# A change to a kernel

A Trainium2 kernel in raw Bass. Each change is traced through the code before it is run; then its result is given, and at the end why.

## The inputs

From the reference program:

~~~python
D_MODEL = 1024
BATCH = 1
SEQ = 1024
DEPTH = 1
MIX_WIDTH = 512
N_BRANCH = 4
MLA_HEADS = 8
QK_NOPE = 64
QK_ROPE = 32
V_HEAD = 64
Q_LORA = 384
KV_LORA = 256
ROPE_THETA = 10000.0
Q_BLOCK = 128
POOL_WINDOWS = (2, 4, 8, 16)
POOL_GROUP = MIX_WIDTH // 4
SSD_HEADS = 8
SSD_HEADDIM = 64
SSD_GROUPS = 2
SSD_STATE = 64
SSD_CHUNK = 128
CONV_WIDTH = 4
SSD_XBC = SSD_HEADS * SSD_HEADDIM + 2 * SSD_GROUPS * SSD_STATE
LRU_BLOCKS = 8
LRU_BLOCK = MIX_WIDTH // LRU_BLOCKS
LRU_C = 8.0
D_FF = 4 * D_MODEL
PLE_DIM = 256
EPS = 1e-6
SPLIT_SIZES = (Q_LORA, KV_LORA, QK_ROPE,
               MIX_WIDTH,
               MIX_WIDTH, SSD_XBC, SSD_HEADS,
               MIX_WIDTH, MIX_WIDTH,
               N_BRANCH * D_MODEL)
IN_COLS = sum(SPLIT_SIZES)
GRID_W = 64
CTX_LEN = 256
CHUNK = 64
GLA_HEADS = 4
GLA_DK = 64
GLA_DV = 128
GLA_GATE_RANK = 16
GLA_GATE_TAU = 16.0
RET_HEADS = 4
RET_DK = 128
RET_DV = 128
RET_GAMMA_EXP0 = 5
ROPE_BASE = 10000.0
N_EXPERTS = 16
EXPERT_FF = 1408
def setup_inputs(seed=0):
    out = dict(first_inputs(seed))
    for name, value in second_inputs(seed + 1).items():
        if name != "x":
            out[name + "_2"] = value
    return out
def setup_inputs(seed=0):
    import zlib
    import numpy as np
    out = dict(_drawn_inputs(seed))
    spreads = {}
    factors = {'q_norm': 8.0,
     'kv_norm': 8.0,
     'ssd_conv_b': 7.222,
     'lru_conv_b': 3.253,
     'lru_b_a': 64.0,
     'lru_b_i': 64.0,
     'g_ple': 7.845,
     'norm1_w_2': 4.745,
     'gla_gate_b_2': 5.283,
     'gla_norm_w_2': 8.0,
     'ret_norm_w_2': 8.0,
     'norm2_w_2': 6.914}
    for name, (base, spread) in spreads.items():
        noise = np.random.default_rng([zlib.crc32(name.encode()), seed]).standard_normal(out[name].shape)
        drawn = base * np.exp(spread * noise) if base else spread * noise
        out[name] = jnp.asarray(drawn.astype(out[name].dtype))
    for name, factor in factors.items():
        out[name] = (out[name] * factor).astype(out[name].dtype)
    return out
~~~

## The kernel

This version passes the check below. Parts that the changes do not touch are left out, as marked.

~~~python
from contextlib import ExitStack
import numpy as np
import concourse.bass as bass
from concourse import mybir
F32 = mybir.dt.float32
F32R = mybir.dt.float32r
I32 = mybir.dt.int32
U32 = mybir.dt.uint32
ALU = mybir.AluOpType
AF = mybir.ActivationFunctionType
AX = mybir.AxisListType
EPS = 1e-6
T = 1024
# ... lines 14 to 20 left out
def offsets(table):
    out, at = {}, 0
# ... lines 23 to 31 left out
        self.at, self.holder, self.strict = {}, {}, False
# ... lines 33 to 36 left out
    def bank(self, b, *event):
        was = self.holder.get(b, ("none",))
        self.holder[b] = event
        return self(*was)
class Sem:
    def __init__(self, count, sem, by):
        self.count, self.sem, self.by, self.n, self.total = count, sem, by, 0, by
    def up(self, *event):
        self.n += self.by
        if event:
            self.count.at[event] = (self.sem, self.n)
        return self.sem, self.by
# ... lines 49 to 55 left out
    def wait_ge(self, sem, value):
        return self
    def then_inc(self, sem, by):
        return self
# ... lines 60 to 67 left out
        self.gen, self.at, self.u = gen, at, 0
    def fill(self, n, *point, least=0):
        for _ in range(n):
# ... lines 71 to 73 left out
        self.at[point] = self.u
# ... lines 75 to 77 left out
        self.at[point] = 10 ** 6
# ... lines 79 to 81 left out
        self.at[point] = self.u
class Follow:
    def __init__(self, gen, at):
        self.gen, self.at, self.u = gen, at, 0
# ... lines 86 to 90 left out
def program(nc, I, out):
    ctx = ExitStack()
    on = Count()
# ... lines 94 to 100 left out
    def sb(name, n, dt=F32, c=ctx, p=128):
        base[name] = nc.sbuf_base
        return c.enter_context(nc.sbuf_tensor(name, [p, n], dt))[:, :]
    def scratch(name, shape):
        return nc.dram_tensor(name, shape, F32, kind="Internal").ap()
# ... lines 106 to 119 left out
    bank = [ctx.enter_context(nc.psum_tensor(f"bank{i}", [128, 512], F32))[:, :] for i in range(8)]
# ... lines 121 to 127 left out
    def half(h):
        return slice(h * 512, h * 512 + 512)
# ... lines 130 to 134 left out
    WH, WL = sb("WH", 2048, F32R), sb("WL", 2048, F32R)
    WR = sb("WR", 3 * 1024)
    stg = sb("stg", 2048)
    res = sb("res", 8 * T)
    aq2 = sb("aq2", 2 * T)
    acq, ac2 = aq2[:, 0:T], aq2[:, T:2 * T]
    md = sb("md", 96)
    mod = md.rearrange("p (m s) -> p m s", s=2)
    cs_ = sb("cs_", 24)
    cf = sb("cf", 16)
    sb("XH_pad", 8, c=c1)
    XH, XL = sb("XH", 8 * T, F32R, c1), sb("XL", 8 * T, F32R, c1)
    first = on.first = sem("first").sem
    def xc(j):
        return res[:, j * T:(j + 1) * T]
    def xs(size, hi=None, lo=None, off=0):
        hi, lo = (XH, XL) if hi is None else (hi, lo)
        return lambda k, a, b: (hi[:, off + k * size + a:off + k * size + b], lo[:, off + k * size + a:off + k * size + b])
    tiles = [(I["w_in"][m], 8) for m in range(60)]
    tiles += [(I["w_branch"][m], 4) for m in range(32)] + [(I["w_out"][m], 8) for m in range(8)]
# ... lines 155 to 161 stand in the diff
    N_OUT, N_FF, N_PLE, N_OUT2 = 92, 100, 196, N_IN2 + 29
    NT = len(tiles)
    w_raw = [dma_sem(f"w_raw{i}") for i in range(3)]
    w_hi, w_lo, w_used = sem("w_hi"), sem("w_lo"), sem("w_used")
    def w_load(e, n):
        if n >= NT:
            return
        src, K = tiles[n]
        if n >= 3:
            e.wait_ge(*on("w_lo", n - 3))
        e.dma_start(WR[:, n % 3 * 1024:n % 3 * 1024 + K * 128], src).then_inc(*w_raw[n % 3].up("w_raw", n))
    def w_split_hi(e, n):
        if n >= NT:
            return
        m = tiles[n][1] * 128
        raw, hi = WR[:, n % 3 * 1024:n % 3 * 1024 + m], WH[:, n % 2 * 1024:n % 2 * 1024 + m]
        if n >= 2:
            e.wait_ge(*on("w_used", n - 2))
        e.wait_ge(*on("w_raw", n))
        e.activation(hi, raw, AF.Copy).then_inc(*w_hi.up("w_hi", n))
    def w_split_lo(e, n):
        if n >= NT:
            return
        m = tiles[n][1] * 128
        raw, hi = WR[:, n % 3 * 1024:n % 3 * 1024 + m], WH[:, n % 2 * 1024:n % 2 * 1024 + m]
        e.wait_ge(*on("w_hi", n))
        e.tensor_tensor(WL[:, n % 2 * 1024:n % 2 * 1024 + m], raw, hi.bitcast(F32), ALU.subtract).then_inc(
            *w_lo.up("w_lo", n))
    def gemm_steps(e, n, x, a, b, bk, last, at_k=None):
        K, j = tiles[n][1], n % 2 * 1024
        e.wait_ge(*on("w_lo", n))
        for k in range(K):
            whi, wlo = (w[:, j + k * 128:j + k * 128 + 128] for w in (WH, WL))
            xhi, xlo = x(k, a, b)
# ... lines 196 to 202 left out
        mm.then_inc(*w_used.up("gemm", n, a))
        if last:
            on.at["w_used", n] = on.at["gemm", n, a]
    def gemm(*args):
        for _ in gemm_steps(*args):
            pass
# ... lines 209 to 214 left out
    def rstd_act(e, r, D, n, banks, key):
# ... lines 216 to 218 left out
        for h in range(0, n, 512):
            b, m = banks[h // 512], min(512, n - h)
            e.wait_ge(*on(*key, "sum", h // 512))
            e.activation(r[:, h:h + m], bank[b][:, 0:m], AF.Ln, scale=1.0 / D, bias=cn("eps")).then_inc(
                *act_norm.up(*key, "mean", h // 512))
        for h in range(0, n, 512):
            m = min(512, n - h)
            e.wait_ge(*on(*key, "mean", h // 512))
            e.activation(r[:, h:h + m], r[:, h:h + m], AF.Exp, scale=-0.5).then_inc(
# ... lines 228 to 240 left out
    def first_sp(e):
        e.dma_start(par, I["par"]).then_inc(*d_par.up())
        e.dma_start(con, I["con"][:, 0:NCON1]).then_inc(*d_par.up("par"))
        for j in range(4):
            e.dma_start(res[:, 2 * j * T:(2 * j + 2) * T].rearrange("p (a t) -> p a t", a=2),
                        I["xT"][2 * j:2 * j + 2].rearrange("a p t -> p a t")).then_inc(*d_x[j].up("x", j))
        for n in range(3):
            w_load(e, n)
    def first_pe(e):
        e.wait_ge(*on("par"))
        e.wait_ge(*on("a0.sum", 7))
        rstd_pe(e, acq, T, (0, 1), ("a0",))
    def first_act(e):
        for j in range(8):
            e.wait_ge(*on("x", j // 2))
            if j > 2:
                e.wait_ge(*on("a0.sum", j - 2))
# ... lines 258 to 263 left out
        for h in range(2):
            for j in range(8):
                e.wait_ge(*on("a0.x", h, j))
                o = j * T + h * 512
                e.activation(XH[:, o:o + 512], xc(j)[:, half(h)], AF.Copy).then_inc(*a0_act.up("a0.hi", h, j))
        e.wait_ge(*on("par"))
        e.activation(cf, pr("cc", 0, 16), AF.Tanh, scale=0.5).then_inc(*a0_act.up("a0.cf"))
    def first_dve(e):
        for j in range(1, 8):
# ... lines 273 to 275 left out
            e.tensor_tensor(acq, acq, sq[:, j % 2 * T:j % 2 * T + T], ALU.add).then_inc(*a0_dve.up("a0.sum", j))
# ... lines 277 to 318 left out
    def inproj_act(e):
        for m in range(60):
            for h in range(2):
                if h == 0 or m >= 28:
                    e.wait_ge(*on("gemm", m, h * 512))
# ... lines 324 to 330 left out
    def inproj_dve(e):
        for m in range(60):
            for h in range(2):
                if h == 1 and m < 28:
                    e.wait_ge(*on("gemm", m, 512))
# ... lines 336 to 392 left out
    def attention_sp(e, st):
        join(e, "first")
        e.dma_start(posr[0:1, :], I["positions"]).then_inc(*d_mla[2].up("mla.pos_in"))
        e.dma_start(uqr, I["w_uq"][:, 1536:3072]).then_inc(*d_mla[0].up("mla.uqr"))
        e.dma_start(vw, I["w_ukv"][:, 1024:2048]).then_inc(*d_mla[1].up("mla.vw"))
        e.dma_start(uq, I["w_uq"][:, 0:1536]).then_inc(*d_mla[3].up())
        e.dma_start(ukv, I["w_ukv"][:, 0:1024]).then_inc(*d_mla[3].up("mla.uq"))
# ... lines 400 to 415 left out
    def attention_pe(e, st):
# ... lines 417 to 423 left out
        for s, key in enumerate(("q", "kv")):
            e.wait_ge(*on("mla.sum", s))
# ... lines 426 to 514 left out
    def attention_act(e, st):
# ... lines 516 to 518 left out
        e.activation(cosT, tB, AF.Sin, scale=0.5).then_inc(*mla_act.up("mla.trig"))
# ... lines 520 to 531 left out
        for tc in range(8):
            e.wait_ge(*on("mla.vp", tc))
            e.activation(vN[:, tc * 512:tc * 512 + 512], bank[B_S[tc % 2][0]][:, :], AF.Copy).then_inc(
# ... lines 535 to 537 left out
        for a in range(2):
            e.activation(k_[a][64:96, :], kr[64:96, :], AF.Copy).then_inc(*mla_act.up())
        attention_proj_act(e, 0, 1)
        st.upto("mla.proj", 0)
        for i in range(4):
            attention_exp_act(e, i, 0)
            attention_exp_act(e, i, 1)
            for u in range(16):
# ... lines 546 to 550 left out
                for k0 in range(0, qb + 1, 4):
# ... lines 552 to 555 left out
                    e.activation(PT[:, a * 2048:a * 2048 + 2048].rearrange("p (k q) -> p k q", k=8)[
                                     :, k0:k0 + kn, ql * 128:ql * 128 + 128],
                                 bank[B_T][:, 0:kn * 128].rearrange("p (k q) -> p k q", q=128), AF.Copy).then_inc(
# ... lines 559 to 565 left out
    def attention_proj_act(e, i, n):
        dst = (q_, k_)[n]
        for h in range(2):
            b = B_S[n][h]
            e.wait_ge(*on("mla.proj", i, n, h))
            e.activation(dst[0][0:64, half(h)], bank[b][0:64, :], AF.Copy).then_inc(*mla_act.up())
            e.activation(dst[1][0:64, half(h)], bank[b][64:128, :], AF.Copy).then_inc(
# ... lines 573 to 578 left out
        for a in range(2):
            hh = 2 * i + a
            e.activation(q_[a][64:96, :], rp[32 * (hh % 4):32 * (hh % 4) + 32, hh // 4 * T:(hh // 4 + 1) * T],
                         AF.Copy).then_inc(*mla_act.up())
    def attention_exp_act(e, i, u):
# ... lines 584 to 590 left out
        for h, k, m in spans((qb + 1) * 128):
            e.activation(Pm[:, u % 2 * T + h:u % 2 * T + h + m], bank[B_S[u % 2][k]][:, 0:m], AF.Exp,
                         bias=mst[:, c4 + 2:c4 + 3], scale=SC, accum_out=mst[:, c4 + 3 + k:c4 + 4 + k]).then_inc(
# ... lines 594 to 596 left out
        V = mla_dve
# ... lines 598 to 664 left out
        for _ in steps:
            pass
    def attention_scale_dve(e, i, u):
        V = mla_dve
# ... lines 669 to 685 left out
        V = mla_dve
# ... lines 687 to 703 left out
        e.activation(t1, t1, AF.Exp, scale=-1.0).then_inc(*A.up(*key, "exp"))
# ... lines 705 to 729 left out
        for _ in log1p_steps(*args):
# ... lines 731 to 802 left out
    def ssd_pe_(e, st):
# ... lines 804 to 847 left out
        for p_ in range(4):
# ... lines 849 to 856 left out
            for i in range(2):
                e.wait_ge(*on("ssd.L", 2 * p_ + i))
# ... lines 859 to 891 left out
        V = ssd_dve
# ... lines 893 to 906 left out
    def ssd_act_(e, st):
        A = ssd_act
# ... lines 909 to 916 left out
        for n, j in enumerate(CONV):
            e.wait_ge(*on("ssd.conv", n))
            e.activation(Eb, xb[:, j * T:(j + 1) * T], AF.Tanh).then_inc(*A.up("ssd.tanh", n))
            st.upto("ssd.conv", n)
        for cc in range(8):
            e.wait_ge(*on("ssd.bmT", cc))
            e.activation(bmN[:, cc * 128:cc * 128 + 128], bank[6 + cc % 2][:, 0:128], AF.Copy).then_inc(
# ... lines 924 to 940 left out
        for j in range(4):
            e.wait_ge(*on("ssd.z_in", j))
            e.wait_ge(*(on("ssd.z", j - 1) if j else on("ssd.skip", 3, 1)))
            e.activation(Lb[:, 0:T], CB[:, j % 2 * T:j % 2 * T + T], AF.Tanh, scale=0.5).then_inc(*A.up("ssd.zt", j))
# ... lines 945 to 961 left out
    def ssd_dve_(e, st):
        V = ssd_dve
# ... lines 964 to 974 left out
        for n, j in enumerate(CONV):
# ... lines 976 to 979 left out
            e.wait_ge(*on("ssd.tanh", n))
# ... lines 981 to 1031 left out
    def ssd_pre_dve(e, h):
        V = ssd_dve
# ... lines 1034 to 1048 left out
        e.tensor_tensor(Lh, Lh, CB[:, g * T:(g + 1) * T], ALU.mult).then_inc(*V.up("ssd.L", h))
# ... lines 1050 to 1084 left out
    def lru_pe_(e, st):
        e.wait_ge(*on("lru.w"))
        for j in range(4):
            st.fill(18, "lru.gate", j)
            e.wait_ge(*on("lru.conv", j))
            for s in range(2):
                for k in range(2):
                    b = B_S[s][k]
                    e.wait_ge(*on.bank(b, "lru.tanh", j, s, k))
# ... lines 1094 to 1100 left out
    def lru_act_(e, st):
        A = lru_act
# ... lines 1103 to 1106 left out
        for j in range(4):
            st.upto("lru.gate", j)
            for s, dst in enumerate((lt1, lt2)):
                for k in range(2):
# ... lines 1111 to 1113 left out
                    e.activation(dst[:, half(k)], bank[B_S[s][k]][:, :], AF.Tanh, scale=0.5,
                                 bias=hb[:, 4 * s + j:4 * s + j + 1]).then_inc(*A.up("lru.tanh", j, s, k))
            e.wait_ge(*on("lru.la", j))
            e.activation(tj(av, j), lt1, AF.Exp).then_inc(*A.up())
            e.activation(tj(mv, j), lt1, AF.Tanh, scale=-1.0).then_inc(*A.up("lru.am", j))
# ... lines 1119 to 1123 left out
        for j in range(4):
# ... lines 1125 to 1129 left out
            e.activation(lt1, lt1, AF.Tanh, scale=0.7978845608028654).then_inc(*A.up("lru.gt", j))
        st.upto("lru", "end")
    def lru_dve_(e, st):
        V = lru_dve
# ... lines 1134 to 1144 left out
        for j in range(4):
# ... lines 1146 to 1150 left out
            e.wait_ge(*on("lru.tanh", j, 1, 1))
# ... lines 1152 to 1187 left out
    def pool_first_sp(e):
        e.dma_start(wp, I["w_pool"]).then_inc(*d_pl[2].up("pl.w"))
# ... lines 1190 to 1213 left out
    def pool_act(e, st):
        for g in range(4):
            st.upto("pool", g)
            for k in range(2):
# ... lines 1218 to 1220 left out
                e.activation(tj(yo, g % 2)[:, half(k)], bank[B_S[g % 2][k]][:, :], AF.Copy,
                             scale=pr("pool_scale", g)).then_inc(*pl_act.up("pl.y", g, k))
    def pool_dve(e, st):
        V = pl_dve
# ... lines 1225 to 1236 left out
            d = ptmp[:, n * 1040:(n + 1) * 1040]
            e.wait_ge(*V.now)
            e.tensor_tensor(d[:, 16:32], cur[:, 16:32], cn("icnt", 16 * g, 16 * g + 16), ALU.mult).then_inc(*V.up())
            e.wait_ge(*V.now)
            e.tensor_tensor(d[:, 16:32], d[:, 16:32], rw[:, 16:32], ALU.subtract).then_inc(*V.up())
            e.scalar_tensor_tensor(d[:, 32:], cur[:, 32:], 1.0 / (2 << g), rw[:, 32:], ALU.mult, ALU.subtract).then_inc(
                *V.up("pl.d", g))
    c2 = ExitStack()
    yr, gr, mrg = sb("yr", 4 * T, c=c2), sb("gr", 3 * T, c=c2), sb("mrg", 8 * T, c=c2)
    c2.close()
    c2 = ExitStack()
    YH, YL = sb("YH", 8 * T, F32R, c2), sb("YL", 8 * T, F32R, c2)
    c2.close()
# ... lines 1250 to 1256 stand in the diff
    pl2_act, pl2_dve, pl2_pool = sem("act_ple"), sem("dve_ple"), sem("pool_ple")
    d_gate = [dma_sem(f"gate{i}") for i in range(3)]
    d_yin = [dma_sem(f"y_in{i}") for i in range(4)]
    d_xin = [dma_sem(f"x_in{i}") for i in range(2)]
    d_ada = [dma_sem(f"ada{i}") for i in range(2)]
    d_p = dma_sem("p_in")
    def q_slot(i):
        return stg[:, i % 4 * 512:i % 4 * 512 + 512]
    def f_slot(i):
        return stg[:, i % 2 * 512:i % 2 * 512 + 512]
    rN = stg[:, T:2 * T]
    def y_ready(e, b):
        for s in ((d_y[0],), d_yp, (d_y[2],), (d_y[3],))[b]:
# ... lines 1270 to 1278 left out
    def branch_sp(e):
# ... lines 1280 to 1294 left out
        for m in range(8):
            for h in range(2):
                if m:
                    e.wait_ge(*on("wo.ev", m - 1, h))
                e.dma_start(ac2[:, half(h)], I["xT"][m][:, half(h)]).then_inc(*d_xin[h].up("wo.x", m, h))
# ... lines 1300 to 1305 left out
    def branch_pe(e):
        for n in range(32):
            b, m = divmod(n, 8)
            off = b % 2 * 4 * T
            for h in range(2):
                bk = (2 * n + h) % 8
                e.wait_ge(*on.bank(bk, "br.ev", n, h))
                gemm(e, 60 + n, xs(T, off=off), h * 512, h * 512 + 512, bk, h == 1,
                     (lambda k: e.wait_ge(*on("br.ylo", 4 * b + k))) if m + h == 0 else None)
        for m in range(8):
            for h in range(2):
                bk = (2 * m + h) % 8
                e.wait_ge(*on.bank(bk, "wo.ev", m, h))
                gemm(e, N_OUT + m, xs(T), h * 512, h * 512 + 512, bk, h == 1,
                     (lambda k: e.wait_ge(*on("wo.lo", h, k))) if m == 0 else None)
    def branch_y_act(e, b, j):
# ... lines 1322 to 1324 left out
        if b > 1:
            e.wait_ge(*on("w_used", 60 + 8 * (b - 2) + 7))
        e.activation(XH[:, o:o + T], tj(yr, n % 4), AF.Copy).then_inc(*br_act.up("br.yhi", n))
    def branch_act(e):
# ... lines 1329 to 1338 left out
        for h in range(2):
            for j in range(8):
                o = j * T + h * 512
                e.wait_ge(*on("br.acc", 24 + j, h))
                e.wait_ge(*on("w_used", 91))
                e.activation(XH[:, o:o + 512], mrg[:, o:o + 512], AF.Copy).then_inc(*br_act.up("wo.hi", h, j))
# ... lines 1345 to 1350 left out
    def next_hi(e, A, key, nxt, gain, m, h):
        o = m * T + h * 512
        e.wait_ge(*on(key + ".res", m, h))
        e.activation(YH[:, o:o + 512], xc(m)[:, half(h)], AF.Copy, scale=pr(gain, m)).then_inc(*A.up(nxt + ".hi", h, m))
# ... lines 1355 to 1359 left out
    def sum_sq_act(e, A, key, m, h):
        q = 2 * m + h
        e.wait_ge(*on(key + ".res", m, h))
        if m:
            if q >= 6:
                e.wait_ge(*on(key + ".q_free", q - 4))
            e.activation(q_slot(q), xc(m)[:, half(h)], AF.Square).then_inc(*A.up(key + ".sq", m, h))
        else:
            e.activation(acq[:, half(h)], xc(m)[:, half(h)], AF.Square).then_inc(*A.up(key + ".sq", m, h))
    def branch_dve(e):
        V = br_dve
# ... lines 1371 to 1380 left out
        for n in range(32):
# ... lines 1382 to 1386 left out
            for h in range(2):
                bk = (2 * n + h) % 8
                dst = mrg[:, m * T + h * 512:m * T + h * 512 + 512]
                e.wait_ge(*on("gemm", 60 + n, h * 512))
                e.wait_ge(*on("br.g", n))
                e.scalar_tensor_tensor(g_[:, half(h)] if b else dst, g_[:, half(h)], 1.0, bank[bk][:, :], ALU.add,
                                       ALU.mult).then_inc(*V.up("br.ev", n, h))
# ... lines 1394 to 1406 left out
        for m in range(8):
            for h in range(2):
                e.wait_ge(*on("gemm", N_OUT + m, h * 512))
                e.wait_ge(*on("wo.x", m, h))
                e.scalar_tensor_tensor(xc(m)[:, half(h)], bank[(2 * m + h) % 8][:, :], 0.5, ac2[:, half(h)],
                                       ALU.mult, ALU.add).then_inc(*V.up("wo.ev", m, h))
# ... lines 1413 to 1418 left out
    def sum_sq_dve(e, V, key, m, h, lag=1):
        q = 2 * m + h - lag
        if 2 <= q < 16:
            e.wait_ge(*on(key + ".sq", q // 2, q % 2))
            a = acq[:, half(q % 2)]
            e.tensor_tensor(a, a, q_slot(q), ALU.add).then_inc(*V.up(key + ".q_free", q))
# ... lines 1425 to 1436 left out
    def norm_pe(e, key):
        e.wait_ge(*on(key[0] + ".sum"))
        rstd_pe(e, acq, T, (6, 7), (key[1],))
# ... lines 1440 to 1443 left out
    NORM_FF, NORM_PLE = ("wo", "ff"), ("ff", "ple")
# ... lines 1445 to 1457 left out
    def ada_load(e, m, i):
        if m:
            e.wait_ge(*on("ada.ev", m - 1, i))
        e.dma_start((ac2, acq)[i], I["w_ada"][m]).then_inc(*d_ada[i].up("ada", m, i))
    def ff_pe_(e):
        for t, (f, two, m) in enumerate(FF):
            if t == 1:
                for i in range(2):
                    for h in range(2):
                        e.wait_ge(*on("ada.diag", i))
                        e.wait_ge(*on.bank(4 + 2 * i + h, "ada.ev", 47, i))
# ... lines 1469 to 1476 left out
            for h in range(2):
                bk = (2 * t + h) % 4
                e.wait_ge(*on.bank(bk, "ff.ev", t, h))
# ... lines 1480 to 1483 left out
    def ff_act_(e):
        A = ff_act
        rstd_act(e, rN, 1024, T, (6, 7), ("ff",))
        def hi(i):
# ... lines 1488 to 1490 left out
            if f >= 2 and i % 8 == 0:
                e.wait_ge(*on("w_used", N_FF + FF.index((f - 2, 1, 7))))
            e.activation(XH[:, o:o + 512], f_slot(i), AF.Copy).then_inc(*A.up("ff.fhi", i))
        for t, (f, two, m) in enumerate(FF):
            for h in range(2):
                if not two:
                    i = f * 8 + 2 * m + h
                    e.wait_ge(*on("ff.ev", t, h))
# ... lines 1499 to 1504 left out
    def ff_dve_(e):
        V = ff_dve
# ... lines 1507 to 1512 left out
        for t, (f, two, m) in enumerate(FF):
            if t == 0:
                e.wait_ge(*on("a0.cv"))
                e.wait_ge(*on("ff", "sum", 1))
# ... lines 1517 to 1521 left out
            if a is not None:
                for i in range(2):
                    raw, to = (ac2, acq)[i], mod[:, a, i:i + 1]
                    e.wait_ge(*on("ada", a, i))
                    for h in range(2):
# ... lines 1527 to 1529 left out
                        e.tensor_tensor_reduce(raw[:, half(h)], raw[:, half(h)], bank[4 + 2 * i + h][:, :], 1.0,
                                               to if h else pr("b_ada", a), ALU.mult, ALU.add, to).then_inc(
                            *V.up("ada.ev", a, i))
            for h in range(2):
                if not two:
                    i = f * 8 + 2 * m + h
                    e.wait_ge(*on("gemm", N_FF + t, h * 512))
# ... lines 1537 to 1539 left out
                    e.scalar_tensor_tensor(f_slot(i), bank[(2 * t + h) % 4][:, :], 0.0, rN[:, half(h)], ALU.max,
                                           ALU.mult).then_inc(*V.up("ff.ev", t, h))
# ... lines 1542 to 1545 left out
                else:
                    rs = xc(m)[:, half(h)]
                    e.wait_ge(*on("gemm", N_FF + t, h * 512))
                    e.tensor_tensor(rs, rs, bank[(2 * t + h) % 4][:, :], ALU.add).then_inc(*V.up("ff.ev", t, h))
                    if f == 7:
                        on.at["ff.res", m, h] = V.now
                        sum_sq_dve(e, V, "ff", m, h)
                        next_lo(e, V, "ple", "g_ple", m, h)
        sum_sq_dve(e, V, "ff", 8, 0)
        e.wait_ge(*V.now)
        for q in range(2):
            e.scalar_tensor_tensor(cs_[:, q * 8:q * 8 + 8], mod[:, 8:16, q], 1.0, pr("norm1", 0, 8), ALU.add,
                                   ALU.mult).then_inc(*V.up("cs"))
    def ff_pool_(e):
        for t in range(96):
            w_split_lo(e, N_FF + t + 2)
# ... lines 1562 to 1581 stand in the diff
        join(e, "ff")
# ... lines 1583 to 1593 stand in the diff
                if m:
                    if i > 2:
                        e.wait_ge(*on("ple.add", i - 1, 0))
                    e.activation(zs[:, half(0)], xc(m)[:, half(h)], AF.Square).then_inc(*A.up("ple.sq", i, 0))
                    if i > 2:
                        e.wait_ge(*on("ple.add", i - 1, 1))
                    e.activation(zs[:, half(1)], xc(m)[:, half(h)], AF.Square, scale=pr("g_final", m)).then_inc(
                        *A.up("ple.sq", i, 1))
                else:
# ... lines 1603 to 1609 stand in the diff
            e.wait_ge(*on("ple.phi", h))
            e.tensor_tensor(PL[:, half(h)], pT[:, half(h)], PH[:, half(h)].bitcast(F32), ALU.subtract).then_inc(
                *V.up("ple.plo", h))
        def add(i):
            if i >= 2:
                for k, a in enumerate((acq, ac2)):
# ... lines 1616 to 1643 stand in the diff
    con2[0] = sb("con2", NCON - NCON1, c=c1)
    XH2, XL2 = sb("XH2", 8 * S, F32R, cX), sb("XL2", 8 * S, F32R, cX)
    hb_, cx = sb("hb_", 2 * T, c=c2), sb("cx", 8 * 256, c=c2)
    rc_, rr_, gc = sb("rc_", 768, c=c2), sb("rr_", T, c=c2), sb("gc", 8, c=c2)
    c2.close()
    f_pe, f_act, f_dve = sem("pe_fin"), sem("act_fin"), sem("dve_fin")
    d_con2, d_cx = dma_sem("con2"), dma_sem("cx")
    d_v = [dma_sem(f"v_out{i}") for i in range(2)]
    d_xb = [dma_sem(f"xb_out{i}") for i in range(4)]
    in2_at = {}
    i2_act, i2_dve = sem("act_in2"), sem("dve_in2")
    SEG = [[(0, 512), (512, 1024)] + ([(1024, 1280)] if m < 7 or 13 <= m < 21 else []) for m in order2]
    IN2_UNITS = [(n, k) for n in range(29) for k in range(len(SEG[n]))]
# ... lines 1657 to 1659 left out
    def upto_v(*ms):
        return sum(len(s) for s in SEG[:1 + max(1, *(order2.index(m) for m in ms))])
    def in2_pe(e):
        for u, (n, s) in enumerate(IN2_UNITS):
# ... lines 1664 to 1668 left out
            for _ in gemm_steps(e, N_IN2 + n, xs(S, XH2, XL2), a, b, in2_bank(n, s), s == len(SEG[n]) - 1, at_k):
                yield u
            yield u + 1
    def in2_act(e):
        for n, s in IN2_UNITS:
            a, b = SEG[n][s]
            if s != 1:
                e.wait_ge(*on("gemm", N_IN2 + n, a))
                if n >= 2:
                    e.wait_ge(*on("v", order2[n - 2]))
                e.activation(stg2[:, n % 2 * S + a:n % 2 * S + b], bank[in2_bank(n, s)][:, 0:b - a], AF.Copy).then_inc(
# ... lines 1680 to 1683 left out
    def in2_dve(e):
        for n, s in IN2_UNITS:
            a, b = SEG[n][s]
            if s == 1:
                e.wait_ge(*on("gemm", N_IN2 + n, a))
# ... lines 1689 to 1708 left out
    def fin_sp(e, st):
        join(e, "ple")
        e.dma_start(con2[0], I["con"][:, NCON1:]).then_inc(*d_con2.up("con2"))
        e.dma_start(cx, I["ctxT"]).then_inc(*d_cx.up("cx"))
# ... lines 1713 to 1722 left out
    def fin_pe(e, st):
        e.wait_ge(*on("ple.sum"))
# ... lines 1725 to 1731 left out
        e.wait_ge(*on("cx.sum"))
# ... lines 1733 to 1739 left out
    def fin_act(e, st):
        A = f_act
# ... lines 1742 to 1744 left out
        for h in range(2):
            e.wait_ge(*on("fin", "sum", h))
            e.activation(acq[:, half(h)], bank[6 + h][:, :], AF.Ln, scale=1.0 / 1024, bias=cn("eps")).then_inc(
# ... lines 1748 to 1751 left out
        for h in range(2):
            e.wait_ge(*on("fin.ln", h))
            e.activation(rr_[:, half(h)], rr_[:, half(h)], AF.Exp, scale=-0.5).then_inc(*A.up("fin.rstd2", h))
        for i in range(16):
# ... lines 1756 to 1764 left out
            if i in (13, 14):
                e.wait_ge(*on("fin", "mean", i - 13))
                e.activation(acq[:, half(i - 13)], acq[:, half(i - 13)], AF.Exp, scale=-0.5).then_inc(
# ... lines 1768 to 1771 left out
        for j in range(8):
            st.upto("cx", j)
            e.wait_ge(*on("cx.x", j))
            e.activation(XH2[:, j * S + T:j * S + S], cx[:, j * 256:(j + 1) * 256], AF.Copy).then_inc(*A.up("cx.hi", j))
        for j in range(8):
            st.upto("xb", j)
    def fin_dve(e, st):
        V = f_dve
# ... lines 1780 to 1813 left out
        e.tensor_tensor(rc_[:, 0:256], rc_[:, 0:256], stg2[:, 1024:1280], ALU.add).then_inc(*V.up("cx.sum"))
# ... lines 1815 to 1851 left out
    def gla_sp(e, st):
# ... lines 1853 to 1855 left out
        e.dma_start(ggw[0:32, :], I["gla_gw"]).then_inc(*d_gla[0].up("gla.w"))
# ... lines 1857 to 1920 left out
    def turn_act(e, A, dst, key):
        for c0, n in G10:
            e.wait_ge(*on(*key, "T", c0))
            e.activation(dst[:, c0 * 128:(c0 + n) * 128], bank[6 + c0 // 4 % 2][:, 0:n * 128], AF.Copy).then_inc(
# ... lines 1925 to 2011 left out
    def gla_act_(e, st):
        A = gla_act
        join(e, "fin")
        for rc in range(2):
# ... lines 2016 to 2021 left out
            for a in range(2):
                for c0, n in G10:
                    e.wait_ge(*on("gla.vT", rc, a, c0))
                    e.activation(gvN.rearrange("p (c x) -> p c x", c=10)[:, c0:c0 + n, a * 128:a * 128 + 128],
                                 v3(bank[6 + c0 // 4 % 2][:, 0:n * 128]), AF.Copy).then_inc(*A.up("gla.vN", rc, a, c0))
            for q in (2, 3):
                st.upto("gla.v", rc, q)
            for d in range(2):
# ... lines 2030 to 2039 left out
                e.activation(gke, gke, AF.Exp, scale=-1.0).then_inc(*A.up())
# ... lines 2041 to 2046 left out
                e.activation(gke, gke, AF.Exp, scale=-1.0).then_inc(*A.up("gla.kexp", rc, d))
# ... lines 2048 to 2051 left out
                for c0, n in G10:
                    e.wait_ge(*on("gla.keT", rc, d, c0))
                    e.activation(gkeN[:, c0 * 128:(c0 + n) * 128], bank[6 + c0 // 4 % 2][:, 0:n * 128],
                                 AF.Copy).then_inc(*A.up("gla.keN", rc, d, c0))
# ... lines 2056 to 2062 left out
                e.activation(gkp, gkp, AF.Exp, scale=-1.0).then_inc(*A.up("gla.kpexp", rc, d))
# ... lines 2064 to 2070 left out
            for a in range(2):
# ... lines 2072 to 2080 left out
                e.activation(gqe, gz[a], AF.Tanh, scale=0.5).then_inc(*A.up("gla.gt", h))
                st.upto("gla.out", h)
    def gla_dve_(e, st):
        V = gla_dve
# ... lines 2085 to 2348 left out
        A = ret_act
# ... lines 2350 to 2377 left out
    def ret_tables_act(e, h):
# ... lines 2379 to 2384 left out
        for d, pos in enumerate(("posf", "posb")):
            e.activation(Dm[:, 256 + d * 128:384 + d * 128], cn(pos), AF.Exp,
                         scale=lg[:, 4 * d + h:4 * d + h + 1]).then_inc(*ret_act.up("ret.pos", h, d))
# ... lines 2388 to 2395 left out
    def ret_k_act(e, h):
        keN = rmem[h % 2]["keN"]
        e.wait_ge(*on("ret.lcs"))
        for c0, n in G10:
            e.wait_ge(*on("ret.kT", h, "T", c0))
            b = bank[ret_turn_bank(h, c0)]
            for d in range(2):
# ... lines 2403 to 2406 left out
                else:
                    for i in range(2):
                        e.activation(keN[d][:, (8 + i) * 128:(9 + i) * 128], b[:, i * 128:i * 128 + 128], AF.Identity,
                                     scale=far if i == d else near).then_inc(*ret_act.up("ret.kT", h, "N", c0))
# ... lines 2411 to 2433 left out
        V, M = ret_dve, rmem[h % 2]
# ... lines 2435 to 2443 left out
        V = ret_dve
# ... lines 2445 to 2520 left out
        V, Ss = ret_dve, rmem[h % 2]["Ss"]
# ... lines 2522 to 2543 left out
        V, M = ret_dve, rmem[h % 2]
# ... lines 2545 to 2550 left out
    c1, c2 = ExitStack(), ExitStack()
# ... lines 2552 to 2604 left out
    def out2_pe(e):
# ... lines 2606 to 2609 left out
        for m in range(8):
            for h in range(2):
                bk = (2 * m + h) % 8
# ... lines 2613 to 2652 left out
    def out2_act(e):
        A = o2_act
# ... lines 2655 to 2672 left out
        e.activation(rs8, rs8, AF.Exp, scale=-0.5).then_inc(*A.up("out2.r8"))
# ... lines 2674 to 2676 left out
        for s in range(2):
            if s:
                for j in range(8):
                    e.wait_ge(*on("out2.x", j))
                    e.activation(tj(h2, j), tj(h2, j), AF.Identity, bias=mod[:, 24 + j, 0:1],
                                 scale=cs_[:, 16 + j:17 + j]).then_inc(*A.up("out2.h", j))
# ... lines 2683 to 2690 left out
    def out2_dve(e):
        V = o2_dve
# ... lines 2693 to 2714 left out
        for m in range(8):
            for h in range(2):
# ... lines 2717 to 2719 left out
                e.scalar_tensor_tensor(rs, bank[(2 * m + h) % 8][:, :], mod[:, 16 + m, 0:1], rs, ALU.mult,
                                       ALU.add).then_inc(*V.up("out2.ev", m, h))
# ... lines 2722 to 2724 left out
        e.wait_ge(*on("w_lo", NT - 1))
# ... lines 2726 to 2796 left out
    def e_hi(e, n):
# ... lines 2798 to 2800 left out
        e.activation(eh(n), ER[n % NR], AF.Copy).then_inc(*x_act.up("e.hi", n))
# ... lines 2802 to 2811 left out
    def experts_sp(e):
# ... lines 2813 to 2816 left out
        e.dma_start(fnw, I["fnorm"].broadcast_to([128, 1024])).then_inc(*d_fnw.up("fnw"))
# ... lines 2818 to 2846 left out
        lo = EL[n % NR]
# ... lines 2848 to 2860 left out
        lo = EL[n % NR]
# ... lines 2862 to 2895 left out
    def turn_x_act(e, x):
        for q in range(2):
# ... lines 2898 to 2901 left out
            e.activation(XEH[:, o:o + 512], bank[6 + q][:, :], AF.Copy).then_inc(*x_act.up("x.hi", x, q))
    def turn_h_act(e, x, q):
# ... lines 2904 to 2907 left out
        e.activation(HH[:, cols], bank[4 + q % 2][:, 0:n], AF.Copy).then_inc(*x_act.up("h.hi", x, q))
    def experts_act(e):
        A = x_act
# ... lines 2911 to 2917 left out
        for n, (x, kind, q) in enumerate(pieces):
# ... lines 2919 to 2924 left out
            if kind == 1:
# ... lines 2926 to 2928 left out
                e.activation(hN[:, q * QW:q * QW + QW], bank[2 * (q % 2)][:, 0:QW], AF.Tanh, scale=0.5).then_inc(
# ... lines 2930 to 2932 left out
        for g in range(2):
# ... lines 2934 to 2942 left out
            e.activation(s4, s4, AF.Ln, scale=1.0 / 1024, bias=cn("eps")).then_inc(*A.up())
            e.wait_ge(*A.now)
            e.activation(s4, s4, AF.Exp, scale=-0.5).then_inc(*A.up("f.rstd", g))
# ... lines 2946 to 2964 left out
        V = x_dve
# ... lines 2966 to 3094 left out
        for _ in inproj_pool(e):
# ... lines 3096 to 3099 left out
        for _ in in2_pool(e):
# ... lines 3101 to 3128 left out
    on.holder = {}
    on.strict = True
    block = ctx.enter_context(nc.Block())
    @block.tensor
    def _(e):
        pe_program(e)
    @block.scalar
    def _(e):
        act_program(e)
    @block.vector
    def _(e):
        dve_program(e)
    @block.gpsimd
    def _(e):
        pool_program(e)
    @block.sync
    def _(e):
# ... lines 3146 to 3150 left out
def layout(x, **A):
    L = {}
    f = np.float32
    ar = np.arange
    L["xT"] = np.ascontiguousarray(x[0].T.reshape(8, 128, 1024))
# ... lines 3156 to 3164 left out
    tile = lambda w: np.ascontiguousarray(
        w.reshape(w.shape[0] // 128, 128, w.shape[1] // 128, 128).transpose(2, 1, 0, 3)).reshape(
            w.shape[1] // 128, 128, -1)
    L["w_in"] = tile(w)
    uq = A["w_uq"][0].reshape(384, 8, 96)
    uq = np.concatenate([uq[:, :, :64].reshape(384, 512), uq[:, :, 64:].reshape(384, 256),
                         uq[:, :, 64:][:, :, sw].reshape(384, 256)], 1)
    L["w_uq"] = np.ascontiguousarray(tile(uq).transpose(1, 0, 2)).reshape(128, 8 * 384)
    ukv = A["w_ukv"][0].reshape(256, 8, 128)
    kn = tile(np.ascontiguousarray(ukv[:, :, :64]).reshape(256, 512)).transpose(1, 0, 2).reshape(128, 1024)
    vv = np.ascontiguousarray(ukv[:, :, 64:]).reshape(2, 128, 512).transpose(1, 0, 2).reshape(128, 1024)
    L["w_ukv"] = np.concatenate([kn, vv], 1)
    wl = np.zeros((2, 4, 128, 128), f)
    for s, n in enumerate(("lru_w_a", "lru_w_i")):
        for b in range(8):
            o = (b % 2) * 64
            wl[s, b // 2, o:o + 64, o:o + 64] = A[n][0, b]
    L["w_lru"] = np.ascontiguousarray(wl.reshape(8, 128, 128).transpose(1, 0, 2)).reshape(128, 1024)
    L["w_branch"] = np.concatenate([tile(A["w_branch"][0, b]) for b in range(4)])
    L["w_out"] = tile(A["w_out"][0])
# ... lines 3185 to 3191 stand in the diff
    L["ctxT"] = np.ascontiguousarray(A["ctx_2"][0].T.reshape(8, 128, 256).transpose(1, 0, 2)).reshape(128, 2048)
    w2 = A["w_in_2"][0]
    L["w_in2"] = tile(np.concatenate([w2[:, 1024:1056], np.zeros((1024, 96), f), w2[:, 256:512], w2[:, 512:1024],
                                      w2[:, 0:256], w2[:, 1056:1568], w2[:, 2080:2592], w2[:, 2592:3104],
                                      w2[:, 1568:2080], w2[:, 3104:3616]], 1))
    gw = np.zeros((32, 2, 256), f)
    for d in range(2):
        gw[16 * d:16 * d + 16, d] = A["gla_gate_w_2"][0, d]
    L["gla_gw"] = gw.reshape(32, 512)
    L["w_out2"] = tile(A["w_out_2"][0])
    L["w_router"] = np.ascontiguousarray(A["w_router_2"][0].reshape(8, 128, 16).transpose(1, 0, 2)).reshape(128, 128)
    row = np.broadcast_to(ar(16)[:, None], (16, 64)).reshape(-1).astype(f)
    cl = np.broadcast_to(ar(64)[None], (16, 64)).reshape(-1).astype(f)
    iv = (f(10000.0) ** (-ar(32, dtype=f) / f(32))).astype(f)
    ang = np.concatenate([iv[:, None] * row[None], iv[:, None] * cl[None]], 0).astype(f)
    L["rope2"] = np.stack([np.concatenate([np.cos(ang)] * 2), np.concatenate([-np.sin(ang), np.sin(ang)])]).astype(f)
    def cut(w, widths, K):
        w = w.reshape(16, K, 128, -1)
        out, at = [], 0
        for n in widths:
            out.append(w[:, :, :, at:at + n].transpose(0, 2, 1, 3).reshape(16, 128, K * n))
            at += n
        return np.concatenate(out, 2)
    L["wg"] = cut(A["w_exp_gate_2"][0], (352,) * 4, 8)
    L["wu"] = cut(A["w_exp_up_2"][0], (352,) * 4, 8)
    L["wd"] = cut(A["w_exp_down_2"][0], (256,) * 4, 11)
    L["w_pool"] = np.ascontiguousarray(A["w_pool"][0].transpose(1, 0, 2)).reshape(128, 512)
    L["positions"] = A["positions"]
# ... lines 3220 to 3223 left out
    col = lambda v: v.reshape(-1, 128).T
# ... lines 3225 to 3278 left out
def kernel(**inputs):
# ... lines 3280 to 3283 left out
    L = layout(**{k: _np.asarray(v) for k, v in inputs.items()})
    nc = _bacc.Bacc("TRN2", target_bir_lowering=False, num_devices=1)
    arrays, I = {}, {}
    for name, a in L.items():
        a = _np.ascontiguousarray(a)
        arrays[f"in_{name}_dram"] = a
        I[name] = nc.dram_tensor(f"in_{name}_dram", a.shape, _mybir.dt.from_np(a.dtype), kind="ExternalInput").ap()
# ... lines 3291 to 3294 left out
~~~

## The check

Each version is built for the chip and then run in the instruction-level simulator with its race detector on. The run must end, and the outputs must be finite and agree with the reference within bounds. A version can fail by a data race, a semaphore race, a deadlock, NaN or inf, wrong values, a read of memory that it has not written, or a refusal by the build. The simulator fills memory that was never written with NaN and refuses most reads of bytes that still belong to an earlier tile.

## Change 1, to the kernel above

~~~diff
--- before.py
+++ after.py
@@ -155,7 +155,8 @@
     for f in range(9):
         tiles += [(I["w_ff1"][4 * f + j], 8) for j in range(4)] if f < 8 else []
         tiles += [(I["w_ff2"][8 * (f - 1) + m], 4) for m in range(8)] if f else []
-    tiles += [x_ for m in range(8) for x_ in ((I["w_ple_gate"][m], 8), (I["w_ple"][m], 2))]
+    PLE = [(0, 0), (1, 0), (0, 1), (0, 2), (0, 3), (1, 1), (0, 4), (0, 5), (0, 6), (0, 7)]
+    tiles += [(I["w_ple" if two else "w_ple_gate"][m], 8) for two, m in PLE]
     order2 = [7, 9, 10, 11, 1, 3, 4, 0, 8, 2, 5, 6, 12, 13, 14, 17, 18, 21, 22, 15, 16, 19, 20, 23, 24, *range(25, 29)]
     N_IN2 = len(tiles)
     tiles += [(I["w_in2"][m], 8) for m in order2] + [(I["w_out2"][m], 8) for m in range(8)]
@@ -1250,7 +1251,7 @@
     c1.close()
     c2 = ExitStack()
     PH, PL, pT = sb("PH", 2 * T, F32R, c2), sb("PL", 2 * T, F32R, c2), sb("pT", 2 * T, c=c2)
-    zs = sb("zs", T, c=c2)
+    zs, pw = sb("zs", T, c=c2), sb("pw", 8 * T, c=c2)
     c2.close()
     br_act, br_dve, br_pool = sem("act_branch"), sem("dve_branch"), sem("pool_branch")
     ff_pe, ff_act, ff_dve, ff_pool = sem("pe_ff"), sem("act_ff"), sem("dve_ff"), sem("pool_ff")
@@ -1562,20 +1563,39 @@
     def ple_sp(e):
         join(e, "ff")
         e.dma_start(pT, I["pT"]).then_inc(*d_p.up("pT"))
-        for t in range(16):
+        for t in range(len(PLE)):
             w_load(e, N_PLE + t + 3)
+    def ple_bank(t, i):
+        return (sum(8 if two else 2 for two, _ in PLE[:t]) + i) % 8
     def ple_pe(e):
-        for m in range(8):
-            for two in range(2):
-                if two and m == 0:
-                    e.wait_ge(*on("ple.plo", 3))
-                for h in range(2):
-                    bk = (4 * m + 2 * two + h) % 8
-                    e.wait_ge(*on.bank(bk, "ple.ev", m, two, h))
-                    gemm(e, N_PLE + 2 * m + two, xs(T, PH, PL) if two else xs(T, YH, YL), h * 512, h * 512 + 512, bk,
-                         h == 1, (lambda k: e.wait_ge(*on("ple.lo", h, k))) if m == 0 and not two else None)
-                    if m + two + h == 0:
-                        norm_pe(e, NORM_PLE)
+        for t, (two, m) in enumerate(PLE):
+            if two:
+                gemm_p(e, t, m)
+                continue
+            for h in range(2):
+                bk = ple_bank(t, h)
+                e.wait_ge(*on.bank(bk, "ple.ev", m, h))
+                gemm(e, N_PLE + t, xs(T, YH, YL), h * 512, h * 512 + 512, bk, h == 1,
+                     (lambda k: e.wait_ge(*on("ple.lo", h, k))) if m == 0 else None)
+                if m + h == 0:
+                    norm_pe(e, NORM_PLE)
+    def gemm_p(e, t, q):
+        n = N_PLE + t
+        e.wait_ge(*on("w_lo", n))
+        e.wait_ge(*on("ple.plo", 3))
+        for i in range(8):
+            m, h = 4 * q + i // 2, i % 2
+            bk = ple_bank(t, i)
+            e.wait_ge(*on.bank(bk, "ple.pw", m, h))
+            for k in range(2):
+                o = n % 2 * 1024 + (i // 2 * 2 + k) * 128
+                whi, wlo = WH[:, o:o + 128], WL[:, o:o + 128]
+                xhi, xlo = xs(T, PH, PL)(k, h * 512, h * 512 + 512)
+                e.matmul(bank[bk][:, :], whi, xhi, start=k == 0, stop=False)
+                e.matmul(bank[bk][:, :], whi, xlo, start=False, stop=False)
+                mm = e.matmul(bank[bk][:, :], wlo, xhi, start=False, stop=k == 1)
+            mm.then_inc(*w_used.up("ple.mm", m, h))
+        on.at["w_used", n] = on.at["ple.mm", m, h]
     def ple_act(e):
         A = pl2_act
         rstd_act(e, rN, 1024, T, (6, 7), ("ple",))
@@ -1583,11 +1603,7 @@
         e.wait_ge(*on("pT"))
         for h in range(4):
             e.activation(PH[:, half(h)], pT[:, half(h)], AF.Copy).then_inc(*A.up("ple.phi", h))
-        for m in range(8):
-            for h in range(2):
-                e.wait_ge(*on("ple.ev", m, 0, h))
-                e.activation(q_slot(h), q_slot(h), AF.Tanh, scale=0.5).then_inc(*A.up("ple.tanh", m, h))
-            w_split_hi(e, N_PLE + 2 * m + 2)
+        def squares(m):
             for h in range(2):
                 i = 2 * m + h
                 e.wait_ge(*on("ple.res", m, h))
@@ -1603,7 +1619,23 @@
                     e.activation(acq[:, half(h)], xc(m)[:, half(h)], AF.Square).then_inc(*A.up("ple.sq", i, 0))
                     e.activation(ac2[:, half(h)], xc(m)[:, half(h)], AF.Square, scale=pr("g_final", m)).then_inc(
                         *A.up("ple.sq", i, 1))
-            w_split_hi(e, N_PLE + 2 * m + 3)
+        for t, (two, m) in enumerate(PLE):
+            if two:
+                for i in range(8):
+                    mp, h = 4 * m + i // 2, i % 2
+                    e.wait_ge(*on("ple.mm", mp, h))
+                    e.activation(pw[:, mp * T + h * 512:mp * T + h * 512 + 512], bank[ple_bank(t, i)][:, :], AF.Copy).then_inc(
+                        *A.up("ple.pw", mp, h))
+                w_split_hi(e, N_PLE + t + 2)
+                if m == 0:
+                    squares(0)
+                continue
+            for h in range(2):
+                e.wait_ge(*on("ple.ev", m, h))
+                e.activation(q_slot(h), q_slot(h), AF.Tanh, scale=0.5).then_inc(*A.up("ple.tanh", m, h))
+            w_split_hi(e, N_PLE + t + 2)
+            if m:
+                squares(m)
     def ple_dve(e):
         V = pl2_dve
         for h in range(4):
@@ -1616,28 +1648,29 @@
                     e.wait_ge(*on("ple.sq", i, k))
                     e.tensor_tensor(a[:, half(i % 2)], a[:, half(i % 2)], zs[:, half(k)], ALU.add).then_inc(
                         *V.up("ple.add", i, k))
-        for m in range(8):
+        for t, (two, m) in enumerate(PLE):
+            if two:
+                continue
             for h in range(2):
                 q = q_slot(h)
-                e.wait_ge(*on("gemm", N_PLE + 2 * m, h * 512))
+                e.wait_ge(*on("gemm", N_PLE + t, h * 512))
                 e.wait_ge(*on("ple", "rstd", h))
                 if m:
                     e.wait_ge(*on("ple.res", m - 1, h))
-                e.tensor_tensor(q, bank[(4 * m + h) % 8][:, :], rN[:, half(h)], ALU.mult).then_inc(
-                    *V.up("ple.ev", m, 0, h))
+                e.tensor_tensor(q, bank[ple_bank(t, h)][:, :], rN[:, half(h)], ALU.mult).then_inc(*V.up("ple.ev", m, h))
             for h in range(2):
                 q, rs = q_slot(h), xc(m)[:, half(h)]
                 e.wait_ge(*on("ple.tanh", m, h))
-                e.wait_ge(*on("gemm", N_PLE + 2 * m + 1, h * 512))
-                e.scalar_tensor_tensor(q, q, 1.0, bank[(4 * m + 2 + h) % 8][:, :], ALU.add, ALU.mult).then_inc(
-                    *V.up("ple.ev", m, 1, h))
+                e.wait_ge(*on("ple.pw", m, h))
+                e.scalar_tensor_tensor(q, q, 1.0, pw[:, m * T + h * 512:m * T + h * 512 + 512], ALU.add, ALU.mult).then_inc(
+                    *V.up())
                 e.wait_ge(*V.now)
                 e.scalar_tensor_tensor(rs, q, 0.5, rs, ALU.mult, ALU.add).then_inc(*V.up("ple.res", m, h))
                 add(2 * m + h - 1)
         add(15)
         on.at["ple.sum",] = V.now
     def ple_pool(e):
-        for t in range(16):
+        for t in range(len(PLE)):
             w_split_lo(e, N_PLE + t + 2)
     c1, cX, c2 = ExitStack(), ExitStack(), ExitStack()
     stg2 = sb("stg2", 2 * S, c=c1)
@@ -3185,7 +3218,7 @@
     L["w_ff1"] = tile(A["w_ff1"][0])
     L["w_ff2"] = np.concatenate([tile(A["w_ff2"][0, q * 512:(q + 1) * 512]) for q in range(8)])
     L["w_ple_gate"] = tile(A["w_ple_gate"][0])
-    L["w_ple"] = tile(A["w_ple"][0])
+    L["w_ple"] = np.ascontiguousarray(tile(A["w_ple"][0]).reshape(2, 4, 128, 256).transpose(0, 2, 1, 3)).reshape(2, 128, 1024)
     L["pT"] = np.ascontiguousarray(A["p"][0, 0].T.reshape(2, 128, 1024).transpose(1, 0, 2)).reshape(128, 2048)
     L["w_ada"] = np.ascontiguousarray(A["w_ada_2"][0].T.reshape(48, 128, 1024))
     L["fnorm"] = np.ascontiguousarray(A["final_norm_w_2"][None])
~~~

### Trace

1. Hunks in order.
- Tile list: 16 PLE weight tiles become 10, ordered by `PLE`; every PLE tile has K=8. `N_IN2` and `NT` shift.
- SBUF: `pw`, 8*T fp32, is added beside PH, PL, pT and zs.
- `ple_sp`, `ple_pool`: trip counts 16 to 10.
- `ple_pe`: gate gemms plus a new `gemm_p` (eight outputs per packed weight tile); banks come from `ple_bank`; events are `ple.ev` m,h, `ple.mm` and `ple.pw`.
- `ple_act`: copies PSUM to `pw`, with the squares moved into a helper.
- `ple_dve`: reads `pw` in place of a bank.
- `layout`: `w_ple` is repacked to [2,128,1024].

2. Tile counts. 60+32+8 = 100 = `N_FF`. The FF part adds 8*4+8*8 = 96, giving `N_PLE` = 196, which still matches the constant. Now `N_IN2` = 206 (was 212), `N_OUT2` = 235, NT = 243 (was 249). The shift is 6, a multiple of both 2 and 3, so WH and WR slot phases are unchanged for every later tile. The list takes `I["w_ple"][0]` and `[1]` and gates 0..7, once each.

3. Weight pipeline ends. FF leaves `w_split_lo` at N_FF+95+2 = N_PLE+1, so PLE starts at N_PLE+2 and ends at 196+9+2 = 207 = N_IN2+1. The loads end at 196+9+3 = 208 = N_IN2+2. The old code ended at the same places relative to `N_IN2`. ACT calls `w_split_hi(e, N_PLE + t + 2)` once in the `two` arm before `continue`, and once in the gate arm: ten calls, none missed.

4. Layout. `tile` of the 256x1024 weight gives [8][128][2*128]. The reshape (2,4,128,256), transposed (0,2,1,3), places block m=4q+mm, row block k, at column mm*256+k*128. `gemm_p` reads `(i // 2 * 2 + k) * 128`: for i=7, k=1 that is 7*128 = 896, the mm=3, k=1 block. It matches and ends at 1024. The load copies K*128 = 1024 columns, and both splits cover 1024.

5. Operands of `gemm_p`. `xs(T, PH, PL)(k, a, b)` spans k*T+a to k*T+b, at most 2048, within PH. Flags per bank: start only on the first matmul at k=0, stop on the last at k=1. Each bank holds one group of 512 fp32 columns, exactly one bank. Groups are in distinct banks, so the Trainium skill's rule in "PSUM — Partial Sum Buffer" that a first matmul clears written bits bank-wide hurts no open group. The wait on `w_lo` n covers WL, and WH through `w_hi`; `ple.plo` 3 covers PL, and PH because each plo follows its phi.

6. Banks.
- t=0 uses 0,1. t=1 uses (2+i)%8 = 2..7,0,1.
- t=2: 2,3. t=3: 4,5. t=4: 6,7. t=5: sum 16, so 0..7. t=6: 24, so 0,1. t=9: 30, so 6,7.

Each use calls `on.bank` with the release event of the engine that reads it: `ple.ev` (DVE) for gates, `ple.pw` (ACT) for packed tiles. ACT and DVE both use `ple_bank(t, ...)` with the same t, so they read the bank written. Does t=1 overrun the norm's banks 6,7? `norm_pe` is issued at t=0, h=0, before them. The bank claims inside `rstd_pe` are left out. Independently of them, i=6 waits `ple.ev` 0,0, but i=4 and i=5 come earlier. What orders those? The printed `ple.plo` 3 wait: plo needs phi, and ACT issues phi after `rstd_act`, whose Ln reads precede its Exp, with `e.wait_ge(*on(*key, "mean", h // 512))` between. So both banks are drained before `gemm_p` starts.

7. First trips for deadlock. PE: gate 0 half 0, norm, gate 0 half 1, then wait plo. ACT: rstd (needs the norm sums, already issued), pT, phi. DVE: plo, then ev 0,0 and 0,1 from the gemm and rstd. ACT: tanh 0, split of 198 (needs `w_used` 196, gate 0). PE: eight mm; its i=6,7 need ev 0, which DVE issued without needing `pw`. ACT: pw 0..3, split of 199 (needs `w_used` 197 = mm 3,1, complete), squares(0). DVE meanwhile waits tanh 0 and pw 0, then does res 0, which frees squares(0). No cycle.

8. Middle trip, t=2, m=1. DVE ev 1,h waits its own res 0,h; ACT tanh, split, squares(1). For i=2 the zs write follows res 1,0. DVE at h=1 calls add(2), needing sq 2. ACT for i=3 waits add 2,0 and add 2,1, both issued by DVE at m=1. DVE does add(3) at m=2, h=0, after tanh 2,0; ACT has done sq 3 before tanh 2. This closes.

9. Packed tile at t=5. Do banks 6,7 hang on work behind it? They need ev 3,h, which needs res 2,h. ACT reaches t=5 after squares(3), needing res 3 and add 6, and DVE supplies both with pw 3 already written. None needs mm 4..7. DVE skips t=5 and issues ev 4,h at t=6, after gate 4. It then waits pw 4, which ACT issued at t=5. `w_used` 201 is aliased to mm 7,1, the last matmul of that tile, so the split of 203 cannot overwrite WH early. PE needs tile 201 split, done by ACT at t=3. Last trip t=9: m=7, res 7,1, then add(14) and add(15); `squares(7)` issues sq 15 after add 14. `ple.sum` is then set.

10. `pw` bytes. Written by ACT at mp*T+h*512, read by DVE at m*T+h*512 after `ple.pw` m,h; all sixteen pieces are written once, each before its read. ACT can read PSUM and write SBUF at fp32. What lies beneath? `c1.close()` precedes this c2. With XH_pad, XH and XL as c1's content, that frees 32+32768+32768 = 65568 bytes. PH 8192 + PL 8192 + pT 8192 + zs 4096 + pw 32768 = 61440. The sum ends 4128 bytes below where YH began, so live YH and YL are clear. Other c1 reuse is in unseen lines.

11. Reuse of the bytes. `pw` now covers parts of XH and XL that the old set did not. ACT writes `pw` after `on("pT")`; that DMA follows `join(e, "ff")`, and the mm wait comes later still. The XL readers are PE gemms of FF, in the joined phase. Afterward, printed `fin_sp` joins "ple", and the final norm starts from `ple.sum`, after DVE's last `pw` read. Some writers of the next overlay are left out; printed ACT writes of XH2 come with waits on `cx.x`.

12. Removed waits and same-engine hazards. The old gemm wait before the second multiply becomes the `ple.pw` wait, which covers the operand read now. DVE keeps `e.wait_ge(*V.now)` between writing q and reading it, as the Trainium skill in "VectorE: DVE Perf Modes" demands for a same-engine read-after-write. PLE events stay on semaphores incremented by one engine each. squares(0) overwrites acq after res 0, which follows rstd and so PE's read of acq.

13. Weighing. Counts, banks, values and wait order close. The riskiest new access is ACT's write of `pw` over old XH/XL bytes beside live YH; it closes by the 61440-byte sum and by `e.wait_ge(*on("pT"))` after the FF join. What remains is the omitted allocation and name lines. The forecast is a pass.

Verdict before the run: it passes the check (chance of passing: 88 in 100).

### Result

The version passed the check. It also gave the right result on a Trainium2 chip.

## Why change 1 passed

A near version deadlocked:

~~~text
DeadlockException: Deadlock detected!
simulate(): machine quiescent with 23 timeline(s) still parked — deadlock:
  core 0 I-22250: parked on SemWait { wait: SyncWait { sync_type: semaphore, id: 166, ant_name: Some("dve_ple"), wait_mode: sem_ge_imm, wait_value: Some(8), wait_reg: None }, receive_overhead_ns: 8 }
  core 0 I-27804: parked on SemWait { wait: SyncWait { sync_type: semaphore, id: 165, ant_name: Some("act_ple"), wait_mode: sem_ge_imm, wait_value: Some(11), wait_reg: None }, receive_overhead_ns: 7 }
[cut]
~~~

From that version to this one:

~~~diff
--- before.py
+++ after.py
@@ -1604,17 +1604,5 @@
         for h in range(4):
             e.activation(PH[:, half(h)], pT[:, half(h)], AF.Copy).then_inc(*A.up("ple.phi", h))
-        for t, (two, m) in enumerate(PLE):
-            w_split_hi(e, N_PLE + t + 2) if two else None
-            if two:
-                for i in range(8):
-                    mp, h = 4 * m + i // 2, i % 2
-                    e.wait_ge(*on("ple.mm", mp, h))
-                    e.activation(pw[:, mp * T + h * 512:mp * T + h * 512 + 512], bank[ple_bank(t, i)][:, :], AF.Copy).then_inc(
-                        *A.up("ple.pw", mp, h))
-                continue
-            for h in range(2):
-                e.wait_ge(*on("ple.ev", m, h))
-                e.activation(q_slot(h), q_slot(h), AF.Tanh, scale=0.5).then_inc(*A.up("ple.tanh", m, h))
-            w_split_hi(e, N_PLE + t + 2)
+        def squares(m):
             for h in range(2):
                 i = 2 * m + h
@@ -1632,4 +1620,21 @@
                     e.activation(ac2[:, half(h)], xc(m)[:, half(h)], AF.Square, scale=pr("g_final", m)).then_inc(
                         *A.up("ple.sq", i, 1))
+        for t, (two, m) in enumerate(PLE):
+            if two:
+                for i in range(8):
+                    mp, h = 4 * m + i // 2, i % 2
+                    e.wait_ge(*on("ple.mm", mp, h))
+                    e.activation(pw[:, mp * T + h * 512:mp * T + h * 512 + 512], bank[ple_bank(t, i)][:, :], AF.Copy).then_inc(
+                        *A.up("ple.pw", mp, h))
+                w_split_hi(e, N_PLE + t + 2)
+                if m == 0:
+                    squares(0)
+                continue
+            for h in range(2):
+                e.wait_ge(*on("ple.ev", m, h))
+                e.activation(q_slot(h), q_slot(h), AF.Tanh, scale=0.5).then_inc(*A.up("ple.tanh", m, h))
+            w_split_hi(e, N_PLE + t + 2)
+            if m:
+                squares(m)
     def ple_dve(e):
         V = pl2_dve
~~~

The easiest place to break was ACT's first trips. `squares(0)` waits `ple.res` 0,0. DVE raises it only after `e.wait_ge(*on("ple.pw", m, h))`, and ACT itself writes `pw` at t=1. The line that keeps this right is `if m == 0:` / `squares(0)`, placed after the eight copies in the packed arm, together with `if m:` in the gate arm.

In the near version the squares stood in the gate arm for every m, so ACT waited for res 0,0 at t=0, before issuing its `pw` copies.

The message fits by count. On `dve_ple`, four plo, two ev and one plain `V.up()` make 7, so 8 is res 0,0. On `act_ple`, four phi, two tanh and four sq make 10, so 11 is pw 0,0. ACT is parked for 8 and DVE for 11; the message names no engines, but the counts match those waits. The earlier `w_split_hi` in the packed arm adds no cycle, since it needs mm 3,1, which waits on ev 0 and not on `pw`.

The deciding rule comes from the code: ACT runs its stream in order, so a wait ahead of the instruction that feeds it never ends. The near version on a chip is not run. This version gave the right result on the chip.

The trace in hindsight. Step 7 decided it: it ran pw 0..3, then squares(0), and had DVE do res 0 between them, which is exactly the order the near version breaks. Steps 8 and 9 carry the same order through m=1 and the second packed tile. Step 10 rests on left-out lines for what `c1` holds, and step 11 for later users of those bytes; the simulator pass settles both for this schedule in the checker. Step 13 named the `pw` overlay as the riskiest access, while the near version shows that the place of `squares(0)` was at least as tight.

To carry over. When work is regrouped so that one engine both feeds another (the `pw` copies) and waits for its result (the squares), check on the first trip that the feeding instructions stand before the wait in that engine's own stream.
